# A change to a kernel

A Trainium2 kernel in Tile for eight cores. Each change is traced through the code before it is run; then its result is given, and at the end why.

## The inputs

From the reference program:

~~~python
D_MODEL = 1024
BATCH = 1
SEQ = 512
DEPTH = 1
CHUNK = 64
Q_BLOCK = 128
SB_HEADS = 8
SB_HEAD_DIM = 64
SB_WIDTH = SB_HEADS * SB_HEAD_DIM
RET_HEADS = 4
RET_KEY_DIM = 128
RET_VALUE_DIM = 128
RET_QK_WIDTH = RET_HEADS * RET_KEY_DIM
RET_V_WIDTH = RET_HEADS * RET_VALUE_DIM
D_FF = 4 * D_MODEL
RMS_EPS = 1e-6
GN_EPS = 1e-5
ROPE_BASE = 10000.0
SPLIT_SIZES = (SB_WIDTH, SB_WIDTH, SB_WIDTH,
               RET_QK_WIDTH, RET_QK_WIDTH, RET_V_WIDTH, RET_V_WIDTH,
               D_MODEL, D_MODEL)
SPLIT_POINTS = tuple(int(p) for p in np.cumsum(SPLIT_SIZES)[:-1])
W_IN_COLS = int(sum(SPLIT_SIZES))
kernel_name = "sandwich_macaron_stickbreak_retention_hybrid"
_drawn_inputs = setup_float32
def setup_float32(seed: int = 0) -> dict:
    key = jax.random.key(0)
    ks = jax.random.split(key, 20)
    def dense(k, fan_in, fan_out):
        return jax.random.normal(k, (DEPTH, fan_in, fan_out), jnp.float32) * fan_in ** -0.5
    def gain(k):
        return 1.0 + 0.02 * jax.random.normal(k, (DEPTH, D_MODEL), jnp.float32)
    return {
        "x": jax.random.normal(ks[0], (BATCH, SEQ, D_MODEL), jnp.float32),
        "g_ffn1_pre": gain(ks[1]),
        "g_ffn1_post": gain(ks[2]),
        "w_ffn1_gate": dense(ks[3], D_MODEL, D_FF),
        "w_ffn1_up": dense(ks[4], D_MODEL, D_FF),
        "w_ffn1_down": dense(ks[5], D_FF, D_MODEL),
        "g_mix_pre": gain(ks[6]),
        "w_in": dense(ks[7], D_MODEL, W_IN_COLS),
        "w_proj_sb": dense(ks[8], SB_WIDTH, D_MODEL),
        "w_proj_ret": dense(ks[9], RET_V_WIDTH, D_MODEL),
        "w_out": dense(ks[10], D_MODEL, D_MODEL),
        "g_mix_post": gain(ks[11]),
        "g_ffn2_pre": gain(ks[12]),
        "g_ffn2_post": gain(ks[13]),
        "w_ffn2_gate": dense(ks[14], D_MODEL, D_FF),
        "w_ffn2_up": dense(ks[15], D_MODEL, D_FF),
        "w_ffn2_down": dense(ks[16], D_FF, D_MODEL),
    }
def setup_float32(seed=0):
    import zlib
    import numpy as np
    out = dict(_drawn_inputs(seed))
    spreads = {}
    factors = {'g_ffn1_pre': 2.904,
     'g_ffn1_post': 4.391,
     'g_mix_post': 11.022,
     'g_ffn2_pre': 19.849,
     'g_ffn2_post': 33.831}
    for name, (base, spread) in spreads.items():
        noise = np.random.default_rng([zlib.crc32(name.encode()), seed]).standard_normal(out[name].shape)
        drawn = base * np.exp(spread * noise) if base else spread * noise
        out[name] = __import__('jax').numpy.asarray(drawn.astype(out[name].dtype))
    for name, factor in factors.items():
        out[name] = (out[name] * factor).astype(out[name].dtype)
    return out
def setup_inputs():
    return {k: jnp.asarray(v).astype(jnp.bfloat16) for k, v in setup_float32(0).items()}
~~~

## The kernel

This version passes the check below. Lines that stand in the diff are not repeated here, as marked.

~~~python
from contextlib import ExitStack
import ml_dtypes
import numpy as np
import concourse.bass as bass
from concourse import mybir
BF = mybir.dt.bfloat16
F32 = mybir.dt.float32
AF = mybir.ActivationFunctionType
OP = mybir.AluOpType
M8 = ("core_a", "core_b", "hbm")
GROUPS = [list(range(8))]
# ... lines 12 to 17 stand in the diff
    return {
        "w_ffn1_gate": col, "w_ffn1_up": col, "w_ffn1_down": row,
        "w_ffn2_gate": col, "w_ffn2_up": col, "w_ffn2_down": row,
        "w_proj_sb": col, "w_proj_ret": col, "w_out": row,
    }
def _tables():
    bf = ml_dtypes.bfloat16
    p = np.arange(128)
    ident = np.eye(128)
    rot = np.zeros((128, 128))
    rot[np.arange(64) + 64, np.arange(64)] = -1.0
    rot[np.arange(64), np.arange(64) + 64] = 1.0
    hide = np.where(p[None, :] >= p[:, None], -1e30, 0.0)
    sel = np.zeros((128, 2, 32))
    for q2 in range(2):
        sel[p, q2, q2 * 16 + p % 16] = 1.0
    small = np.concatenate([rot, hide, sel.reshape(128, -1)], 1)
    grp = (p[:, None] % 16 == p[None, :] % 16).astype(np.float32) / 1024.0
    pos = np.arange(512)
    inv = 10000.0 ** (-(np.arange(64) / 64.0))
    ang = inv[:, None] * pos[None, :]
    cos = np.concatenate([np.cos(ang)] * 2, 0)
    sin = np.concatenate([np.sin(ang)] * 2, 0)
    per = np.zeros((8, 128, 256 + NB * 384))
    for core in range(8):
        head, par = core // 2, core % 2
        lg = np.log(1.0 - 2.0 ** (-5.0 - head))
        c = np.arange(64)
        for w in range(4):
            d = (3 - w) * 128 + par * 64 + c[None, :] - p[:, None]
            per[core, :, w * 64:(w + 1) * 64] = np.where(d >= 0, np.exp(np.maximum(d, 0) * lg), 0.0)
        for t in range(NB):
            b = 256 + t * 384
            qp = t * 128 + par * 64 + c
            kp = t * 128 + p
            sc = 128.0 ** -0.5
            per[core, :, b:b + 192] = np.concatenate([cos[:, qp], cos[:, kp] * sc], 1)
            per[core, :, b + 192:b + 384] = np.concatenate([sin[:, qp], sin[:, kp] * sc], 1)
    return ident.astype(bf), small.astype(bf), grp, per.astype(bf)
def kernel(tc, ins, outs):
    nc = tc.nc
    ident_np, small_np, grp_np, per_np = _tables()
    ident_d = nc.inline_tensor(ident_np, name="kident")
    small_d = nc.inline_tensor(small_np, name="ksmall")
    grp_d = nc.inline_tensor(grp_np, name="kgrp")
    per_d = nc.inline_tensor(per_np, name="kper")
    pid = nc.sync.partition_id()
    par64 = (nc.vector.partition_id() % 2) * 64
    hd128 = (pid // 2) * 128
    sb64 = pid * 64
# ... lines 68 to 76 stand in the diff
            if after is not None:
                tc.add_manual_dep(
                    d.ins, after.ins.name,
                    mybir.DependencyInfo(mybir.DependencyClass.Sync, mybir.DependencyReason.DATA),
                    reason="keeps loads out of the exchanges' way")
            return d
        xt = [cst.tile([128, 1024], BF, name=f"xt{t}") for t in range(NB)]
        xrows = ins["x"][0].rearrange("(t p) d -> t p d", p=128)
        load(xt[0][:], xrows[0])
        ident_t = cst.tile([128, 128], BF, name="ident")
# ... lines 87 to 100 stand in the diff
        for t in range(NB):
            nc.gpsimd.memset(left[:, t, (t + 1) * 128:(t + 1) * 128 + 1], 1.0)
        def ffn_weights(i):
            wg = [cst.tile([128, 2, 512], BF, name=f"wg{i}_{c}") for c in range(4)]
            wu = [cst.tile([128, 2, 512], BF, name=f"wu{i}_{c}") for c in range(4)]
            wd = [cst.tile([128, 2, 1024], BF, name=f"wd{i}_{c}", tag=f"wd{c}") for c in range(2)]
            g = ins[f"w_ffn{i}_gate"][0].rearrange("(c k p) f -> c p k f", c=4, p=128)
            u = ins[f"w_ffn{i}_up"][0].rearrange("(c k p) f -> c p k f", c=4, p=128)
            d = ins[f"w_ffn{i}_down"][0].rearrange("(c k p) f -> c p k f", c=2, p=128)
            def gu(c, after=None):
                load(wg[c][:], g[c], after)
                load(wu[c][:], u[c])
            def down(c, after=None):
                load(wd[c][:], d[c], after)
            return (wg, wu, wd), gu, down
        W = {}
        W[1], gu1, down1 = ffn_weights(1)
        W[2], gu2, down2 = ffn_weights(2)
        for c in range(4):
            gu1(c)
        load(xt[2][:], xrows[2])
        for c in range(2):
            down1(c)
        load(xt[3][:], xrows[3])
        win = ins["w_in"][0].rearrange("(k p) f -> p k f", p=128)
        wsb = cst.tile([128, 8, 128], BF, name="wsb")
        wv = cst.tile([128, 8, 192], BF, name="wv")
        wqr = cst.tile([128, 8, 128], BF, name="wqr")
        wkr = cst.tile([128, 8, 128], BF, name="wkr")
        wgr = cst.tile([128, 8, 128], BF, name="wgr")
        wgt = cst.tile([128, 8, 2, 128], BF, name="wgt")
        per = cst.tile([128, per_np.shape[2]], BF, name="per")
        decay = per[:, 0:256].rearrange("p (w c) -> p w c", w=4)
        wps = cst.tile([128, 8, 128], BF, name="wps")
        wpr = cst.tile([128, 4, 128], BF, name="wpr")
        wo = cst.tile([128, 1024], BF, name="wo")
        small = cst.tile([128, small_np.shape[1]], BF, name="small")
        rot, hide = small[:, 0:128], small[:, 128:256]
        sel = small[:, 256:320].rearrange("p (q m) -> p q m", q=2)
        grp = cst.tile([128, 128], F32, name="grp")
        gpost = cst.tile([128, 3, 128], BF, name="gpost")
        xown = cst.tile([128, NB, 128], BF, name="xown")
        xv = ins["x"][0].rearrange("(t S s) (q c) -> S q s t c", t=NB, S=8, q=8)
        def own(*qs):
            for q in qs:
                load(xown[q * 16:(q + 1) * 16], xv[bass.ds(pid, 1), q].squeeze(0))
        load(wsb[:, :, 0:64], win[:, :, bass.ds(sb64, 64)])
        load(small[:], small_d[:, :])
        load(wsb[:, :, 64:128], win[:, :, bass.ds(sb64 + 512, 64)])
        load(grp[:], grp_d[:, :])
        for j, n in enumerate(("g_ffn1_post", "g_mix_post", "g_ffn2_post")):
            load(gpost[:, j, :], ins[n][0].rearrange("(q c) -> q c", q=8).unsqueeze(1).broadcast_to([8, 16, 128]))
        load(wkr[:], win[:, :, bass.ds(hd128 + 2048, 128)])
        own(0, 1, 2)
        load(wqr[:], win[:, :, bass.ds(hd128 + 1536, 128)])
        own(3, 4, 5)
        load(wv[:, :, 0:64], win[:, :, bass.ds(sb64 + 1024, 64)])
        own(6, 7)
        def loads_1(a):
            load(wv[:, :, 64:192], win[:, :, bass.ds(hd128 + 2560, 128)], a)
            load(per[:], per_d[bass.ds(pid, 1)].squeeze(0))
        def loads_2(a):
            load(wgr[:], win[:, :, bass.ds(hd128 + 3072, 128)], a)
        def loads_3(a):
            load(wgt[:, :, 0, :], win[:, :, bass.ds(pid * 128 + 3584, 128)], a)
            load(wgt[:, :, 1, :], win[:, :, bass.ds(pid * 128 + 4608, 128)])
        def loads_4(a):
            ps_v = ins["w_proj_sb"][0].rearrange("(r d) c -> d r c", d=64)
            load(wps[0:64], ps_v, a)
            load(wps[64:128], ps_v)
# ... lines 171 to 188 stand in the diff
        def exchange(src, view=lambda a: a, **kw):
            i = len(used)
            used.append(i)
# ... lines 192 to 517 stand in the diff
~~~

## The check

Each version is built for the chip and then run in the instruction-level simulator with its race detector on. The run must end, and the outputs must be finite and agree with the reference within bounds. A version can fail by a data race, a semaphore race, a deadlock, NaN or inf, wrong values, a read of memory that it has not written, or a refusal by the build. The simulator fills memory that was never written with NaN and refuses most reads of bytes that still belong to an earlier tile. Tile gives a tile its slot at its first write; tiles of one tag take their slots in the order in which the code first writes them, while other ready work may be reordered; a deadlock over slots is found when the kernel is built.

## Change 1, to the kernel above

~~~diff
--- before.py
+++ after.py
@@ -12,6 +12,17 @@
 RMS_EPS = 1e-6
 GN_EPS = 1e-5
 NB = 4
+ORDER = (
+    "nrm.0 nrm.1 pt.0 pt.0 h.0 pt.1 pt.1 h.0 h.0 h.0 h.1 h.0 h.0 h.1 h.0 nrm.2 h.0 h.1 h.1 h.1 nrm.3 "
+    "gains.0 h.1 pt.2 h.1 d.0 h.1 e.0 pt.3 pt.3 d.1 pt.2 e.1 h.2 h.3 h.2 h.2 h.2 h.3 s.0 h.2 h.2 r.0 h.2 "
+    "h.3 s.1 h.2 L1.0 h.3 q.0 h.3 r.1 h.3 h.3 h.3 p.0 d.2 e.2 q.1 L2.0 d.3 e.3 p.1 pq.0 L3.0 L4.0 L5.0 "
+    "L6.0 L7.0 L8.0 L9.0 L10.0 L11.0 s.2 z.0 r.2 pv.0 kq.0 s.3 pq.1 q.2 wt.0 r.3 pp.0 z.1 pr.0 kq.1 pv.1 "
+    "q.3 rs.0 pr.1 wt.1 ga.0 ga.1 gb.1 pp.1 gb.0 p.2 r2.0 p.3 rs.1 r2.1 po.0 po.1 pq.2 pq.3 gb.3 z.2 kq.2 "
+    "z.3 kq.3 pv.3 pr.2 pv.2 pr.3 gb.2 pp.3 pm.1 wt.2 ga.2 pp.2 ga.3 wt.3 pm.0 po2.1 rs.3 rs.2 po2.0 r2.3 "
+    "r2.2 s.1 r.1 po.3 s.0 po.2 r.0 q.1 pm.3 p.1 pm.2 q.0 po2.3 po2.2 p.0 h.1 h.1 h.1 h.1 h.1 h.1 s.2 h.1 "
+    "h.1 r.2 h.0 h.0 h.0 h.0 h.0 q.2 h.0 s.3 h.0 h.0 r.3 p.2 d.1 e.1 d.0 q.3 e.0 h.2 h.2 p.3 h.2 h.2 h.2 "
+    "h.2 h.2 s.0 h.2 h.3 h.3 fin.0 s.1 h.3 h.3 h.3 d.2 e.2 fin.1 h.3 h.3 h.3 d.3 s.2 e.3 fin.2 s.3 fin.3"
+).split()
 def input_shard_spec():
     col = (None, None, M8)
     row = (None, M8, None)
@@ -68,9 +79,9 @@
     with ExitStack() as es:
         cst = es.enter_context(tc.sbuf_pool(name="cst", bufs=1))
         wk = es.enter_context(tc.sbuf_pool(name="wk", bufs=2))
-        psA = es.enter_context(tc.psum_pool(name="psA", bufs=4))
-        psD = es.enter_context(tc.psum_pool(name="psD", bufs=2))
-        psS = es.enter_context(tc.psum_pool(name="psS", bufs=2))
+        ps = es.enter_context(tc.psum_pool(name="ps", bufs=8))
+        def bank(shape, dt=F32):
+            return ps.tile(shape, dt, name="bank", tag="bank")
         es.enter_context(tc.manual_schedule(engines={mybir.EngineType.PE, mybir.EngineType.SP}))
         def load(out, in_, after=None):
             d = nc.sync.dma_start(out=out, in_=in_)
@@ -87,14 +98,14 @@
         load(ident_t[:], ident_d[:, :])
         ident = ident_t[:]
         load(xt[1][:], xrows[1])
-        gr = cst.tile([24, 128], BF, name="gr")
-        for j, n in enumerate(("g_ffn1_pre", "g_mix_pre", "g_ffn2_pre")):
-            nc.scalar.dma_start(out=gr[j * 8:(j + 1) * 8, :], in_=ins[n][0].rearrange("(k p) -> k p", p=128))
         heat = cst.tile([128, 128], BF, name="heat")
         nc.vector.memset(heat[:], 0.0)
         warm = cst.tile([128, 1], F32, name="warm")
         nc.vector.memset(warm[:], 0.0)
         nc.scalar.activation(warm[:], warm[:], AF.Sigmoid)
+        gr = cst.tile([24, 128], BF, name="gr")
+        for j, n in enumerate(("g_ffn1_pre", "g_mix_pre", "g_ffn2_pre")):
+            nc.scalar.dma_start(out=gr[j * 8:(j + 1) * 8, :], in_=ins[n][0].rearrange("(k p) -> k p", p=128))
         nh = cst.tile([128, 1], F32, name="nh")
         nc.gpsimd.memset(nh[:], -0.5)
         left = cst.tile([128, NB, 513], F32, name="left")
@@ -171,18 +182,19 @@
         def loads_5(a):
             load(wpr[:], ins["w_proj_ret"][0].rearrange("(r d) c -> d r c", d=128), a)
             load(wo[:], ins["w_out"][0])
-        dummy = psS.tile([128, 512], F32, name="dummy", tag="S")
+        pe = []
+        def mm(*a, **k):
+            pe[:] = [nc.tensor.matmul(*a, **k)]
+        def tr(*a):
+            pe[:] = [nc.tensor.transpose(*a)]
+        dummy = bank([128, 512])
         for _ in range(34):
-            nc.tensor.matmul(dummy[:, 0:128], lhsT=heat[:], rhs=heat[:], start=True, stop=True)
-        gps = psS.tile([128, 24], BF, name="gps", tag="S")
-        nc.tensor.transpose(gps[:], gr[:], ident[0:24, 0:24])
+            mm(dummy[:, 0:128], lhsT=heat[:], rhs=heat[:], start=True, stop=True)
+        gps = bank([128, 24], BF)
+        tr(gps[:], gr[:], ident[0:24, 0:24])
         gpre = cst.tile([128, 3, 8], F32, name="gpre")
         nc.scalar.copy(gpre[:], gps[:].rearrange("p (j k) -> p j k", j=3))
         gph = cst.tile([128, 3, 128], F32, name="gph")
-        def rstd_of(ms):
-            r = wk.tile([128, 1], F32, name="rstd", tag="rstd", bufs=4)
-            nc.gpsimd.tensor_tensor(r[0:ms.shape[0]], ms, nh[0:ms.shape[0]], OP.pow)
-            return r
         land = [cst.tile([128, 1024], BF, name=f"land{i}") for i in range(7 * NB)]
         cc = es.enter_context(tc.collective(replica_groups=GROUPS, shared_outs=[a[:] for a in land], sems=7 * NB))
         used = []
@@ -192,326 +204,318 @@
             inc = cc.remote_dma_broadcast_einops(view(land[i][:]), src, remote_sem=cc.sems[i], **kw)
             cc.wait_inc(cc.sems[i], inc, acquire=[view(land[i][:])])
             return view(land[i][:])
-        MM = 0.066
-        def first_norm(t, box):
-            ss = wk.tile([128, 2], F32, name="ss2", tag="ss2", bufs=4)
-            junk = wk.tile([128, 1024], BF, name="junk", tag="junk")
-            nc.scalar.activation(junk[:, 0:512], xt[t][:, 0:512], AF.Square, accum_out=ss[:, 0:1])
-            nc.vector.scalar_tensor_tensor(junk[:, 512:], xt[t][:, 512:], 1.0, xt[t][:, 512:], OP.mult, OP.mult,
-                                           accum_out=ss[:, 1:2])
-            ms = wk.tile([128, 1], F32, name="ms", tag="ms", bufs=4)
-            me = wk.tile([128, 1], F32, name="me", tag="me", bufs=4)
-            nc.vector.tensor_scalar(me[:], ss[:, 1:2], 1.0 / 1024, RMS_EPS, OP.mult, OP.add)
-            nc.vector.scalar_tensor_tensor(ms[:], ss[:, 0:1], 1.0 / 1024, me[:], OP.mult, OP.add)
-            r = rstd_of(ms[:])
-            hTs = []
-            for h in range(2):
-                hb = wk.tile([128, 512], BF, name="hb", tag="hb", bufs=4)
-                nc.vector.tensor_scalar(hb[:], xt[t][:, h * 512:(h + 1) * 512], r[:], None, OP.mult)
-                pt = psD.tile([128, 4, 128], BF, name="pt", tag="D")
+        def tmp(name, shape, dt=F32, bufs=2):
+            return wk.tile(shape, dt, name=name, tag=name, bufs=bufs)
+        def rstd_of(ms):
+            r = tmp("rstd", [128, 1], bufs=4)
+            nc.gpsimd.tensor_tensor(r[0:ms.shape[0]], ms, nh[0:ms.shape[0]], OP.pow)
+            return r
+        ksall = cst.tile([64, 512], BF, name="ksall")
+        krall = cst.tile([128, 512], BF, name="krall")
+        vall = cst.tile([128, NB, 192], BF, name="vall")
+        def mean_square(t, split):
+            ss = tmp("ss2", [128, 2], bufs=4)
+            junk = tmp("junk", [128, 1024], BF)
+            ms = tmp("ms", [128, 1], bufs=4)
+            if split:
+                nc.scalar.activation(junk[:, 0:512], xt[t][:, 0:512], AF.Square, accum_out=ss[:, 0:1])
+                nc.vector.scalar_tensor_tensor(junk[:, 512:], xt[t][:, 512:], 1.0, xt[t][:, 512:], OP.mult, OP.mult,
+                                               accum_out=ss[:, 1:2])
+                me = tmp("me", [128, 1], bufs=4)
+                nc.vector.tensor_scalar(me[:], ss[:, 1:2], 1.0 / 1024, RMS_EPS, OP.mult, OP.add)
+                nc.vector.scalar_tensor_tensor(ms[:], ss[:, 0:1], 1.0 / 1024, me[:], OP.mult, OP.add)
+            else:
+                nc.scalar.activation(junk[:], xt[t][:], AF.Square, accum_out=ss[:, 0:1])
+                nc.vector.tensor_scalar(ms[:], ss[:, 0:1], 1.0 / 1024, RMS_EPS, OP.mult, OP.add)
+            return ms
+        class Block:
+            def __init__(self, t):
+                self.t = t
+            def nrm(self):
+                t = self.t
+                r = rstd_of(mean_square(t, t == 0)[:])
+                self.hb = []
+                for h in range(2):
+                    hb = tmp("hb", [128, 512], BF, bufs=4)
+                    nc.vector.tensor_scalar(hb[:], xt[t][:, h * 512:(h + 1) * 512], r[:], None, OP.mult)
+                    self.hb.append(hb)
+                self.hT = []
+            def pt(self):
+                h = len(self.hT)
+                pt = bank([128, 4, 128], BF)
                 for k in range(4):
-                    nc.tensor.transpose(pt[:, k, :], hb[:, k * 128:(k + 1) * 128], ident)
+                    tr(pt[:, k, :], self.hb[h][:, k * 128:(k + 1) * 128], ident)
                 hT = wk.tile([128, 4, 128], BF, name="hT1", tag=f"hT1_{h}", bufs=3)
                 g = gpre[:, 0, 4 * h:4 * h + 4].unsqueeze(2)
                 nc.vector.tensor_tensor(hT[:], pt[:], g.broadcast_to([128, 4, 128]), OP.mult)
-                hTs.append(hT)
-            box.append(lambda k: hTs[k // 4][:, k % 4, :])
-            yield 8 * MM, 1.0
-        def ffn(i, rhs, box, outer_k=False):
-            wg, wu, wd = W[i]
-            act = wk.tile([128, 4, 128], BF, name="act", tag="act")
-            def mm(ps, m, j, k):
-                w = (wg, wu)[j][k // 2]
-                nc.tensor.matmul(ps[:, m % 2, j, :], lhsT=w[:, k % 2, m * 128:(m + 1) * 128], rhs=rhs(k),
-                                 start=(k == 0 and (not outer_k or (m % 2 == 0 and j == 0))), stop=(k == 7),
-                                 skip_group_check=outer_k)
-            def evac(ps, b):
-                sg = wk.tile([128, 2, 128], BF, name="sg", tag="sg")
-                nc.scalar.activation(sg[:], ps[:, :, 0, :], AF.Sigmoid)
-                sw = wk.tile([128, 2, 128], F32, name="sw", tag="sw")
-                nc.vector.tensor_tensor(sw[:], sg[:], ps[:, :, 0, :], OP.mult)
-                nc.vector.tensor_tensor(act[:, 2 * b:2 * b + 2, :], sw[:], ps[:, :, 1, :], OP.mult)
-            def gu_tile():
-                return psA.tile([128, 2, 2, 128], F32, name="gu", tag="A")
-            if outer_k:
-                ps = [gu_tile(), gu_tile()]
-                for c in range(4):
-                    for m in range(4):
+                self.hT.append(hT)
+                self.rhs = lambda k: self.hT[k // 4][:, k % 4, :]
+                self.ffn = 1
+                self.step = 0
+            def mm(self, gu, m, j, k, outer):
+                w = W[self.ffn][j][k // 2]
+                mm(gu[:, m % 2, j, :], lhsT=w[:, k % 2, m * 128:(m + 1) * 128], rhs=self.rhs(k),
+                                 start=(k == 0 and (not outer or (m % 2 == 0 and j == 0))), stop=(k == 7),
+                                 skip_group_check=outer)
+            def evac(self, gu):
+                sg = tmp("sg", [128, 2, 128], BF)
+                nc.scalar.activation(sg[:], gu[:, :, 0, :], AF.Sigmoid)
+                sw = tmp("sw", [128, 2, 128])
+                nc.vector.tensor_tensor(sw[:], sg[:], gu[:, :, 0, :], OP.mult)
+                act = tmp("act", [128, 2, 128], BF, bufs=4)
+                nc.vector.tensor_tensor(act[:], sw[:], gu[:, :, 1, :], OP.mult)
+                self.act.append(act)
+            def h(self):
+                i, self.step = self.step, self.step + 1
+                if i == 0:
+                    self.act, self.gu = [], []
+                if self.ffn == 1 and self.t < 2:
+                    c, b = divmod(i, 2)
+                    if c == 0:
+                        self.gu.append(bank([128, 2, 2, 128]))
+                    for m in (2 * b, 2 * b + 1):
                         for j in range(2):
                             for k in (2 * c, 2 * c + 1):
-                                mm(ps[m // 2], m, j, k)
-                        if c == 3 and m % 2:
-                            evac(ps[m // 2], m // 2)
-                    yield 16 * MM, (1.1 if c == 3 else 1.6 - 16 * MM)
-            else:
-                for b in range(2):
-                    ps1 = gu_tile()
-                    for m in (2 * b, 2 * b + 1):
-                        for j in range(2):
-                            for k in range(8):
-                                mm(ps1, m, j, k)
-                        if m % 2:
-                            evac(ps1, b)
-                        yield 16 * MM, (1.1 if m == 3 else 0)
-            src = wk.tile([128, 1024], BF, name="src", tag="src")
-            for n in range(2):
-                pd = psD.tile([128, 512], F32, name="pd", tag="D")
+                                self.mm(self.gu[b], m, j, k, True)
+                    if c == 3:
+                        self.evac(self.gu[b])
+                else:
+                    m, j = divmod(i, 2)
+                    if i % 4 == 0:
+                        self.gu.append(bank([128, 2, 2, 128]))
+                    for k in range(8):
+                        self.mm(self.gu[-1], m, j, k, False)
+                    if i % 4 == 3:
+                        self.evac(self.gu[-1])
+            def drain(self, n, pd):
+                if n == 0:
+                    self.src = tmp("src", [128, 1024], BF)
+                    nc.scalar.copy(self.src[:, 0:512], pd[:])
+                else:
+                    nc.vector.tensor_copy(self.src[:, 512:], pd[:])
+                    self.rcv = exchange(self.src[:], rearrange="R (S s) f -> S (R s) f")
+            def down(self, n):
+                pd = bank([128, 512])
                 for k in range(4):
-                    nc.tensor.matmul(pd[:], lhsT=act[:, k, :], rhs=wd[k // 2][:, k % 2, n * 512:(n + 1) * 512],
+                    mm(pd[:], lhsT=self.act[k // 2][:, k % 2, :],
+                                     rhs=W[self.ffn][2][k // 2][:, k % 2, n * 512:(n + 1) * 512],
                                      start=(k == 0), stop=(k == 3))
-                drain(src[:, n * 512:(n + 1) * 512], pd, n)
-                if n == 1:
-                    box.append(a2a(src))
-                yield 16 * MM, (3.2 if n else 0)
-        def drain(dst, pd, n):
-            if n == 0:
-                nc.scalar.copy(dst, pd[:])
-            else:
-                nc.vector.tensor_copy(dst, pd[:])
-        def a2a(src):
-            return exchange(src[:], rearrange="R (S s) f -> S (R s) f")
-        def stat(src, pcol, eps):
-            junk = wk.tile([128, 128], BF, name="junk2", tag="junk2")
-            ss = wk.tile([128, 1], F32, name="ss", tag="ss", bufs=4)
-            nc.scalar.activation(junk[:], src, AF.Square, accum_out=ss[:])
-            nc.tensor.matmul(pcol, lhsT=grp[:], rhs=ss[:], start=True, stop=True)
-            ms = wk.tile([128, 1], F32, name="ms", tag="ms", bufs=4)
-            nc.vector.tensor_scalar(ms[:], pcol, eps, None, OP.add)
-            return rstd_of(ms[:])
-        def residual(rcv, j, eps, xprev, odt, box, hook=None):
-            ps = psS.tile([128, 512], F32, name="sum", tag="S")
-            for q2 in range(2):
-                for g in range(4):
-                    q = 2 * g + q2
-                    last = nc.tensor.matmul(ps[32 * g:32 * g + 32, 0:128], lhsT=sel[:, q2, :],
-                                            rhs=rcv[:, q * 128:(q + 1) * 128], start=(q2 == 0), stop=(q2 == 1),
-                                            tile_position=(0, 32 * g))
-            if hook:
-                hook(last)
-            yield 4 * MM, 0.6
-            r = stat(ps[:, 0:128], ps[:, 128:129], eps)
-            t1 = wk.tile([128, 128], F32, name="t1", tag="t1")
-            nc.vector.scalar_tensor_tensor(t1[:], ps[:, 0:128], r[:], gph[:, j, :], OP.mult, OP.mult)
-            xn = wk.tile([128, 128], odt, name="xn", tag=f"xn{j}", bufs=4)
-            nc.vector.tensor_tensor(xn[:], t1[:], xprev, OP.add)
-            box.append(xn)
-            yield MM, 2.0
-        def to_all(xn, j, box, hook=None):
-            ps = psS.tile([128, 512], F32, name="st2", tag="S")
-            r = stat(xn[:], ps[:, 0:1], RMS_EPS)
-            hb = wk.tile([128, 128], BF, name="hb2", tag="hb2")
-            nc.vector.tensor_scalar(hb[:], xn[:], r[:], None, OP.mult)
-            yield MM, 1.1
-            pt = psS.tile([128, 8, 16], BF, name="pt2", tag="S")
-            nc.tensor.transpose(pt[:].rearrange("p k r -> p (k r)"), hb[:], ident)
-            mine = wk.tile([128, 8, 16], BF, name="mine", tag="mine")
-            last = nc.vector.tensor_tensor(mine[:], pt[:], gpre[:, j, :].unsqueeze(2).broadcast_to([128, 8, 16]),
-                                           OP.mult)
-            every = exchange(mine[:], view=lambda a: a.rearrange("p (R k r) -> p R k r", R=8, k=8),
-                             repeat="R p k r -> S p R k r")
-            if hook:
-                hook(last)
-            box.append(every)
-            yield MM, 2.8
-        ksall = cst.tile([64, 512], BF, name="ksall")
-        krall = cst.tile([128, 512], BF, name="krall")
-        vall = cst.tile([128, NB, 192], BF, name="vall")
-        projected = set()
-        def project(t, every, S):
-            rhs = lambda k: every[:, :, k, :]
-            hs = wk.tile([128, 8, 128], BF, name="hs", tag="hs")
-            nc.vector.tensor_copy(hs[:].rearrange("p k (R s) -> p R k s", R=8), every[:])
-            hq = wk.tile([128, 8, 64], BF, name="hq", tag="hq")
-            nc.vector.tensor_copy(hq[:], hs[:, :, bass.ds(par64, 64)])
-            pq = psA.tile([128, 128], F32, name="pq", tag="A")
-            for k in range(8):
-                nc.tensor.matmul(pq[:], lhsT=wsb[:, k, :], rhs=rhs(k), start=(k == 0), stop=(k == 7))
-            S["qs"] = qs = wk.tile([64, 128], BF, name="qs", tag="qs")
-            nc.scalar.mul(qs[:], pq[0:64, :], 0.125)
-            nc.vector.tensor_copy(ksall[:, t * 128:(t + 1) * 128], pq[64:128, :])
-            yield 8 * MM, 0
-            pqk = psA.tile([128, 192], F32, name="pqk", tag="A")
-            for k in range(8):
-                nc.tensor.matmul(pqk[:, 64:192], lhsT=wkr[:, k, :], rhs=rhs(k), start=(k == 0), stop=(k == 7))
-            for k in range(8):
-                nc.tensor.matmul(pqk[:, 0:64], lhsT=wqr[:, k, :], rhs=hq[:, k, :], start=(k == 0), stop=(k == 7))
-            raw = wk.tile([128, 192], BF, name="raw", tag="raw")
-            nc.scalar.copy(raw[:], pqk[:])
-            b = 256 + t * 384
-            c1 = wk.tile([128, 192], F32, name="c1", tag="c1")
-            nc.vector.tensor_tensor(c1[:], pqk[:], per[:, b:b + 192], OP.mult)
-            yield 12 * MM, 0
-            pv = psA.tile([128, 192], F32, name="pv", tag="A")
-            for k in range(8):
-                nc.tensor.matmul(pv[:], lhsT=hs[:, k, :], rhs=wv[:, k, :], start=(k == 0), stop=(k == 7))
-            nc.scalar.copy(vall[:, t, :], pv[:])
-            pp = psA.tile([128, 192], F32, name="pp", tag="A")
-            nc.tensor.matmul(pp[:], lhsT=rot, rhs=raw[:], start=True, stop=True)
-            c2 = wk.tile([128, 192], F32, name="c2", tag="c2")
-            nc.vector.tensor_tensor(c2[:], pp[:], per[:, b + 192:b + 384], OP.mult)
-            S["qr"] = qr = wk.tile([128, 64], BF, name="qr", tag="qr")
-            nc.vector.tensor_tensor(qr[:], c1[:, 0:64], c2[:, 0:64], OP.add)
-            nc.vector.tensor_tensor(krall[:, t * 128:(t + 1) * 128], c1[:, 64:192], c2[:, 64:192], OP.add)
-            projected.add(t)
-            yield 14 * MM, 0
-            pr = psA.tile([64, 128], F32, name="pr", tag="A")
-            for k in range(8):
-                nc.tensor.matmul(pr[:], lhsT=hq[:, k, :], rhs=wgr[:, k, :], start=(k == 0), stop=(k == 7))
-            tg = wk.tile([64, 128], F32, name="tg", tag="tg")
-            nc.scalar.activation(tg[:], pr[:], AF.Sigmoid)
-            S["sg"] = sgr = wk.tile([64, 128], F32, name="sgr", tag="sgr")
-            nc.vector.tensor_tensor(sgr[:], tg[:], pr[:], OP.mult)
-            yield 8 * MM, 0.3
-        def gates(t, every, S):
-            pg = psA.tile([128, 2, 128], F32, name="pg", tag="A")
-            for j in range(2):
+                self.drain(n, pd)
+            def d(self):
+                self.down(0)
+            def e(self):
+                self.down(1)
+            def stat(self, src, pcol):
+                junk = tmp("junk2", [128, 128], BF)
+                ss = tmp("ss", [128, 1], bufs=4)
+                nc.scalar.activation(junk[:], src, AF.Square, accum_out=ss[:])
+                self.ss, self.pcol = ss, pcol
+            def rstd(self):
+                mm(self.pcol, lhsT=grp[:], rhs=self.ss[:], start=True, stop=True)
+                ms = tmp("ms", [128, 1], bufs=4)
+                nc.vector.tensor_scalar(ms[:], self.pcol, RMS_EPS, None, OP.add)
+                return rstd_of(ms[:])
+            def s(self):
+                self.sum = bank([128, 512])
+                for q2 in range(2):
+                    for g in range(4):
+                        q = 2 * g + q2
+                        mm(self.sum[32 * g:32 * g + 32, 0:128], lhsT=sel[:, q2, :],
+                                         rhs=self.rcv[:, q * 128:(q + 1) * 128], start=(q2 == 0), stop=(q2 == 1),
+                                         tile_position=(0, 32 * g))
+                self.stat(self.sum[:, 0:128], self.sum[:, 128:129])
+            def residual(self, j, odt):
+                r = self.rstd()
+                t1 = tmp("t1", [128, 128])
+                nc.vector.scalar_tensor_tensor(t1[:], self.sum[:, 0:128], r[:], gph[:, j, :], OP.mult, OP.mult)
+                xn = tmp("xn", [128, 128], odt, bufs=4)
+                nc.vector.tensor_tensor(xn[:], t1[:], xown[:, self.t, :] if j == 0 else self.x[:], OP.add)
+                self.x = xn
+            def r(self):
+                self.residual(self.stage, F32)
+                self.st = bank([128, 1])
+                self.stat(self.x[:], self.st[:])
+            def q(self):
+                r = self.rstd()
+                self.hx = tmp("hb2", [128, 128], BF)
+                nc.vector.tensor_scalar(self.hx[:], self.x[:], r[:], None, OP.mult)
+            def p(self):
+                pt = bank([128, 8, 16], BF)
+                tr(pt[:].rearrange("p k r -> p (k r)"), self.hx[:], ident)
+                mine = tmp("mine", [128, 8, 16], BF)
+                g = gpre[:, self.stage + 1, :].unsqueeze(2)
+                nc.vector.tensor_tensor(mine[:], pt[:], g.broadcast_to([128, 8, 16]), OP.mult)
+                self.every = exchange(mine[:], view=lambda a: a.rearrange("p (R k r) -> p R k r", R=8, k=8),
+                                      repeat="R p k r -> S p R k r")
+                every = self.every
+                self.rhs = lambda k: every[:, :, k, :]
+                self.stage += 1
+                self.ffn = 2
+                self.step = 0
+            def fin(self):
+                self.residual(2, BF)
+                t = self.t
+                xall = exchange(self.x[:], view=lambda a: a.rearrange("p (q c) -> p q c", q=8),
+                                repeat="R (q s) c -> S (R s) q c", sizes={"s": 16})
+                nc.sync.dma_start(out=outs[0][0, t * 128:(t + 1) * 128, :], in_=xall.rearrange("p q c -> p (q c)"))
+            def pq(self):
+                t = self.t
+                self.hs = tmp("hs", [128, 8, 128], BF)
+                nc.vector.tensor_copy(self.hs[:].rearrange("p k (R s) -> p R k s", R=8), self.every)
+                self.hq = tmp("hq", [128, 8, 64], BF)
+                nc.vector.tensor_copy(self.hq[:], self.hs[:, :, bass.ds(par64, 64)])
+                pq = bank([128, 128])
                 for k in range(8):
-                    nc.tensor.matmul(pg[:, j, :], lhsT=wgt[:, k, j, :], rhs=every[:, :, k, :],
-                                     start=(k == 0), stop=(k == 7))
-            S["gate"] = gate = wk.tile([128, 2, 128], F32, name="gate", tag="gate", bufs=3)
-            nc.scalar.activation(gate[:], pg[:], AF.Sigmoid)
-            yield 16 * MM, 0.4
-        def attend(t, every, S):
-            n = (t + 1) * 128
-            z = psA.tile([128, 512], F32, name="z", tag="A")
-            nc.tensor.matmul(z[:, 0:n], lhsT=S["qs"][:], rhs=ksall[:, 0:n], start=True, stop=False,
-                             skip_group_check=True)
-            nc.tensor.matmul(z[:, n - 128:n], lhsT=ident, rhs=hide, start=False, stop=True, skip_group_check=True)
-            keep = wk.tile([128, 512], F32, name="keep", tag="keep")
-            nc.scalar.activation(keep[:, 0:n], z[:, 0:n], AF.Sigmoid, scale=-1.0)
-            take = wk.tile([128, 512], BF, name="take", tag="take")
-            nc.scalar.activation(take[:, 0:n], z[:, 0:n], AF.Sigmoid)
-            lf = left[:, t, :]
-            nc.vector.tensor_tensor_scan(lf[:, 0:n][:, ::-1], keep[:, 0:n][:, ::-1], keep[:, 0:n][:, ::-1],
-                                         1.0, OP.mult, OP.bypass)
-            w = wk.tile([128, 512], BF, name="w", tag="w")
-            nc.vector.tensor_tensor(w[:, 0:n], take[:, 0:n], lf[:, 1:n + 1], OP.mult)
-            prs = psA.tile([128, t + 1, 64], F32, name="prs", tag="A")
-            for i in range(t + 1):
-                nc.tensor.matmul(prs[:, i, :], lhsT=krall[:, i * 128:(i + 1) * 128], rhs=S["qr"][:],
-                                 start=True, stop=True)
-            sd = wk.tile([128, t + 1, 64], BF, name="sd", tag="sd")
-            nc.vector.tensor_tensor(sd[:], prs[:], decay[:, 3 - t:4, :], OP.mult)
-            yield (1.5 * t + 2.5) * MM, 0
-            yield from gates(t, every, S)
-            pr2 = psD.tile([64, 128], F32, name="pr2", tag="D")
-            for i in range(t + 1):
-                nc.tensor.matmul(pr2[:], lhsT=sd[:, i, :], rhs=vall[:, i, 64:192], start=(i == 0), stop=(i == t))
-            st = wk.tile([64, 6], F32, name="bn", tag="bn")
-            nc.vector.bn_stats(st[:], pr2[:])
-            mv = wk.tile([64, 2], F32, name="mv", tag="mv")
-            nc.vector.bn_aggr(mv[:], st[:])
-            ve = wk.tile([64, 1], F32, name="ve", tag="ve")
-            nc.vector.tensor_scalar(ve[:], mv[:, 1:2], GN_EPS, None, OP.add)
-            r = rstd_of(ve[:])
-            on = wk.tile([64, 128], F32, name="on", tag="on")
-            nc.vector.tensor_scalar(on[:], pr2[:], mv[:, 0:1], r[0:64], OP.subtract, OP.mult)
-            orow = wk.tile([64, 128], BF, name="orow", tag="orow")
-            nc.vector.tensor_tensor(orow[:], on[:], S["sg"][:], OP.mult)
-            yield (t + 1) * MM, 1.0 + 0.6 * t
-            wt = psS.tile([128, 4, 128], BF, name="wt", tag="S")
-            for i in range(t + 1):
-                nc.tensor.transpose(wt[:, i, :], w[:, i * 128:(i + 1) * 128], ident)
-            wT = wk.tile([128, 4, 128], BF, name="wT", tag="wT")
-            nc.scalar.copy(wT[:, 0:t + 1, :], wt[:, 0:t + 1, :])
-            yield (t + 1) * MM, 0.6
-            om = wk.tile([128, 128], BF, name="om", tag="om")
-            po = psD.tile([128, 64], F32, name="po", tag="D")
-            for i in range(t + 1):
+                    mm(pq[:], lhsT=wsb[:, k, :], rhs=self.rhs(k), start=(k == 0), stop=(k == 7))
+                self.qs = tmp("qs", [64, 128], BF, bufs=4)
+                nc.scalar.mul(self.qs[:], pq[0:64, :], 0.125)
+                nc.vector.tensor_copy(ksall[:, t * 128:(t + 1) * 128], pq[64:128, :])
+            def kq(self):
+                pqk = bank([128, 192])
+                for k in range(8):
+                    mm(pqk[:, 64:192], lhsT=wkr[:, k, :], rhs=self.rhs(k), start=(k == 0), stop=(k == 7))
+                for k in range(8):
+                    mm(pqk[:, 0:64], lhsT=wqr[:, k, :], rhs=self.hq[:, k, :], start=(k == 0),
+                                     stop=(k == 7))
+                self.raw = tmp("raw", [128, 192], BF)
+                nc.scalar.copy(self.raw[:], pqk[:])
+                b = 256 + self.t * 384
+                self.c1 = tmp("c1", [128, 192])
+                nc.vector.tensor_tensor(self.c1[:], pqk[:], per[:, b:b + 192], OP.mult)
+            def pv(self):
+                pv = bank([128, 192])
+                for k in range(8):
+                    mm(pv[:], lhsT=self.hs[:, k, :], rhs=wv[:, k, :], start=(k == 0), stop=(k == 7))
+                nc.scalar.copy(vall[:, self.t, :], pv[:])
+            def pp(self):
+                t = self.t
+                pp = bank([128, 192])
+                mm(pp[:], lhsT=rot, rhs=self.raw[:], start=True, stop=True)
+                c2 = tmp("c2", [128, 192])
+                b = 256 + t * 384
+                nc.vector.tensor_tensor(c2[:], pp[:], per[:, b + 192:b + 384], OP.mult)
+                self.qr = tmp("qr", [128, 64], BF, bufs=4)
+                nc.vector.tensor_tensor(self.qr[:], self.c1[:, 0:64], c2[:, 0:64], OP.add)
+                nc.vector.tensor_tensor(krall[:, t * 128:(t + 1) * 128], self.c1[:, 64:192], c2[:, 64:192], OP.add)
+            def pr(self):
+                pr = bank([64, 128])
+                for k in range(8):
+                    mm(pr[:], lhsT=self.hq[:, k, :], rhs=wgr[:, k, :], start=(k == 0), stop=(k == 7))
+                tg = tmp("tg", [64, 128])
+                nc.scalar.activation(tg[:], pr[:], AF.Sigmoid)
+                self.sg = tmp("sgr", [64, 128], bufs=4)
+                nc.vector.tensor_tensor(self.sg[:], tg[:], pr[:], OP.mult)
+            def gate(self, j):
+                pg = bank([128, 128])
+                for k in range(8):
+                    mm(pg[:], lhsT=wgt[:, k, j, :], rhs=self.every[:, :, k, :], start=(k == 0),
+                                     stop=(k == 7))
+                gate = tmp(f"gate{j}", [128, 128], bufs=4)
+                nc.scalar.activation(gate[:], pg[:], AF.Sigmoid)
+                return gate
+            def ga(self):
+                self.g0 = self.gate(0)
+            def gb(self):
+                self.g1 = self.gate(1)
+            def z(self):
+                t = self.t
+                n = (t + 1) * 128
+                z = bank([128, 512])
+                mm(z[:, 0:n], lhsT=self.qs[:], rhs=ksall[:, 0:n], start=True, stop=False,
+                                 skip_group_check=True)
+                mm(z[:, n - 128:n], lhsT=ident, rhs=hide, start=False, stop=True, skip_group_check=True)
+                keep = tmp("keep", [128, 512])
+                nc.scalar.activation(keep[:, 0:n], z[:, 0:n], AF.Sigmoid, scale=-1.0)
+                take = tmp("take", [128, 512], BF)
+                nc.scalar.activation(take[:, 0:n], z[:, 0:n], AF.Sigmoid)
+                lf = left[:, t, :]
+                nc.vector.tensor_tensor_scan(lf[:, 0:n][:, ::-1], keep[:, 0:n][:, ::-1], keep[:, 0:n][:, ::-1],
+                                             1.0, OP.mult, OP.bypass)
+                self.w = tmp("w", [128, 512], BF)
+                nc.vector.tensor_tensor(self.w[:, 0:n], take[:, 0:n], lf[:, 1:n + 1], OP.mult)
+            def wt(self):
+                t = self.t
+                wt = bank([128, 4, 128], BF)
+                for i in range(t + 1):
+                    tr(wt[:, i, :], self.w[:, i * 128:(i + 1) * 128], ident)
+                self.wT = tmp("wT", [128, 4, 128], BF)
+                nc.scalar.copy(self.wT[:, 0:t + 1, :], wt[:, 0:t + 1, :])
+            def rs(self):
+                t = self.t
+                prs = bank([128, t + 1, 64])
+                for i in range(t + 1):
+                    mm(prs[:, i, :], lhsT=krall[:, i * 128:(i + 1) * 128], rhs=self.qr[:],
+                                     start=True, stop=True)
+                self.sd = tmp("sd", [128, 4, 64], BF)
+                nc.vector.tensor_tensor(self.sd[:, 0:t + 1], prs[:], decay[:, 3 - t:4, :], OP.mult)
+            def r2(self):
+                t = self.t
+                pr2 = bank([64, 128])
+                for i in range(t + 1):
+                    mm(pr2[:], lhsT=self.sd[:, i, :], rhs=vall[:, i, 64:192], start=(i == 0), stop=(i == t))
+                st = tmp("bn", [64, 6])
+                nc.vector.bn_stats(st[:], pr2[:])
+                mv = tmp("mv", [64, 2])
+                nc.vector.bn_aggr(mv[:], st[:])
+                ve = tmp("ve", [64, 1])
+                nc.vector.tensor_scalar(ve[:], mv[:, 1:2], GN_EPS, None, OP.add)
+                r = rstd_of(ve[:])
+                on = tmp("on", [64, 128])
+                nc.vector.tensor_scalar(on[:], pr2[:], mv[:, 0:1], r[0:64], OP.subtract, OP.mult)
+                self.orow = tmp("orow", [64, 128], BF)
+                nc.vector.tensor_tensor(self.orow[:], on[:], self.sg[:], OP.mult)
+            def po(self):
+                t = self.t
+                om = tmp("om", [128, 128], BF)
+                po = bank([128, 64])
+                for i in range(t + 1):
+                    for u in range(2):
+                        mm(po[u * 64:(u + 1) * 64, :], lhsT=vall[:, i, 0:64],
+                                         rhs=self.wT[:, i, u * 64:(u + 1) * 64], start=(i == 0), stop=(i == t),
+                                         tile_position=(0, u * 64))
+                nc.scalar.copy(om[:, 0:64], po[:])
+                pt = bank([128, 64], BF)
+                tr(pt[:], self.orow[:], ident[0:64, 0:64])
+                nc.vector.tensor_copy(om[:, 64:128], pt[:])
+                self.oall = exchange(om[:], view=lambda a: a.rearrange("p (R f) -> p R f", R=8),
+                                     repeat="R p f -> S p R f")
+            def pm(self):
+                oall = self.oall
+                pm = [bank([128, 64]) for _ in range(2)]
+                for r in range(8):
+                    for u in range(2):
+                        mm(pm[u][:], lhsT=wps[u * 64:(u + 1) * 64, r, :],
+                                         rhs=oall[u * 64:(u + 1) * 64, r, 0:64], start=(r == 0), stop=(r == 7),
+                                         tile_position=(u * 64, 0))
+                pr = bank([128, 128])
+                for d in range(4):
+                    mm(pr[:], lhsT=wpr[:, d, :], rhs=oall[:, 2 * d:2 * d + 2, 64:128],
+                                     start=(d == 0), stop=(d == 3))
+                mg = tmp("mg", [128, 2, 128])
                 for u in range(2):
-                    nc.tensor.matmul(po[u * 64:(u + 1) * 64, :], lhsT=vall[:, i, 0:64],
-                                     rhs=wT[:, i, u * 64:(u + 1) * 64], start=(i == 0), stop=(i == t),
-                                     tile_position=(0, u * 64))
-            nc.scalar.copy(om[:, 0:64], po[:])
-            pt = psS.tile([128, 64], BF, name="pto", tag="S")
-            nc.tensor.transpose(pt[:], orow[:], ident[0:64, 0:64])
-            nc.vector.tensor_copy(om[:, 64:128], pt[:])
-            S["oall"] = exchange(om[:], view=lambda a: a.rearrange("p (R f) -> p R f", R=8),
-                                 repeat="R p f -> S p R f")
-            yield (t + 2) * MM, 3.0
-        def merge(S, box):
-            oall = S["oall"]
-            pm = [psA.tile([128, 256], F32, name="pm", tag="A") for _ in range(2)]
-            for r in range(8):
-                for u in range(2):
-                    nc.tensor.matmul(pm[u][:, 0:64], lhsT=wps[u * 64:(u + 1) * 64, r, :],
-                                     rhs=oall[u * 64:(u + 1) * 64, r, 0:64], start=(r == 0), stop=(r == 7),
-                                     tile_position=(u * 64, 0))
-            pr = psA.tile([128, 128], F32, name="pmr", tag="A")
-            for d in range(4):
-                nc.tensor.matmul(pr[:], lhsT=wpr[:, d, :], rhs=oall[:, 2 * d:2 * d + 2, 64:128],
-                                 start=(d == 0), stop=(d == 3))
-            mg = wk.tile([128, 2, 128], F32, name="mg", tag="mg")
-            gate = S["gate"]
-            for u in range(2):
-                nc.vector.tensor_tensor(mg[:, 0, u * 64:(u + 1) * 64], gate[:, 0, u * 64:(u + 1) * 64],
-                                        pm[u][:, 0:64], OP.mult)
-            nc.vector.tensor_tensor(mg[:, 1, :], gate[:, 1, :], pr[:], OP.mult)
-            m = wk.tile([128, 128], BF, name="m", tag="m")
-            nc.vector.tensor_tensor(m[:], mg[:, 0, :], mg[:, 1, :], OP.add)
-            yield 8 * MM, 1.0
-            src = wk.tile([128, 1024], BF, name="src", tag="src")
-            for n in range(2):
-                pd = psD.tile([128, 512], F32, name="pd", tag="D")
-                nc.tensor.matmul(pd[:], lhsT=m[:], rhs=wo[:, n * 512:(n + 1) * 512], start=True, stop=True)
-                drain(src[:, n * 512:(n + 1) * 512], pd, n)
-            box.append(a2a(src))
-            yield 8 * MM, 3.2
-        def finish(t, x3):
-            xall = exchange(x3[:], view=lambda a: a.rearrange("p (q c) -> p q c", q=8),
-                            repeat="R (q s) c -> S (R s) q c", sizes={"s": 16})
-            nc.sync.dma_start(out=outs[0][0, t * 128:(t + 1) * 128, :], in_=xall.rearrange("p q c -> p (q c)"))
-        def gu_at(c):
-            return lambda a: gu2(c, a)
-        def down_at(c):
-            return lambda a: down2(c, a)
-        hooks = {(0, 0): loads_1, (0, 1): loads_2, (1, 0): loads_3, (1, 1): loads_4, (2, 0): loads_5,
-                 (2, 1): gu_at(0), (3, 0): gu_at(1), (3, 1): gu_at(2), (0, 2): gu_at(3), (1, 2): down_at(0),
-                 (0, 3): down_at(1)}
-        stage = [0] * NB
-        tiny = [False] * NB
-        def block(t):
-            b, r, x, e, S = [], [], [], [], {}
-            yield from first_norm(t, b)
-            yield from ffn(1, b[0], r, outer_k=(t < 2))
-            stage[t] = 1
-            tiny[t] = True
-            yield from residual(r[0], 0, RMS_EPS, xown[:, t, :], F32, x, hooks.get((t, 0)))
-            yield from to_all(x[0], 1, e, hooks.get((t, 1)))
-            tiny[t] = False
-            yield from project(t, e[0], S)
-            while t and (t - 1) not in projected:
-                yield 0, 0.3
-            yield from attend(t, e[0], S)
-            stage[t] = 2
-            yield from merge(S, r)
-            stage[t] = 3
-            tiny[t] = True
-            yield from residual(r[1], 1, RMS_EPS, x[0][:], F32, x, hooks.get((t, 2)))
-            yield from to_all(x[1], 2, e, hooks.get((t, 3)))
-            tiny[t] = False
-            yield from ffn(2, lambda k: e[1][:, :, k, :], r)
-            tiny[t] = True
-            yield from residual(r[2], 2, RMS_EPS, x[1][:], BF, x)
-            finish(t, x[2])
-        gens = [block(t) for t in range(NB)]
-        ready = [0.0, 0.5, 9.0, 9.0]
-        now = 0.0
-        scaled = False
-        live = set(range(NB))
-        while live:
-            can = [t for t in live if ready[t] <= now + 0.05]
-            if can:
-                t = min(can, key=lambda t: (not tiny[t], stage[t], t))
-            else:
-                t = min(live, key=lambda t: (ready[t], t))
-            got = next(gens[t], None)
-            if got is None:
-                live.remove(t)
-                continue
-            if not scaled:
-                scaled = True
+                    nc.vector.tensor_tensor(mg[:, 0, u * 64:(u + 1) * 64], self.g0[:, u * 64:(u + 1) * 64],
+                                            pm[u][:], OP.mult)
+                nc.vector.tensor_tensor(mg[:, 1, :], self.g1[:], pr[:], OP.mult)
+                self.m = tmp("m", [128, 128], BF)
+                nc.vector.tensor_tensor(self.m[:], mg[:, 0, :], mg[:, 1, :], OP.add)
+            def po2(self):
+                for n in range(2):
+                    pd = bank([128, 512])
+                    mm(pd[:], lhsT=self.m[:], rhs=wo[:, n * 512:(n + 1) * 512], start=True, stop=True)
+                    self.drain(n, pd)
+            stage = 0
+        loads = {
+            "L1": loads_1, "L2": loads_2, "L3": loads_3, "L4": loads_4, "L5": loads_5,
+            "L6": lambda a: gu2(0, a), "L7": lambda a: gu2(1, a), "L8": lambda a: gu2(2, a),
+            "L9": lambda a: gu2(3, a), "L10": lambda a: down2(0, a), "L11": lambda a: down2(1, a),
+        }
+        blocks = [Block(t) for t in range(NB)]
+        for item in ORDER:
+            name, t = item.split(".")
+            if name in loads:
+                loads[name](pe[-1])
+            elif name == "gains":
                 for j, f in ((0, 0.5), (1, 1.0), (2, 0.5)):
                     nc.gpsimd.tensor_scalar(gph[:, j, :], gpost[:, j, :], f, None, OP.mult)
-            now = max(now, ready[t]) + got[0]
-            ready[t] = now + got[1]
+            else:
+                getattr(blocks[int(t)], name)()
~~~

### Trace

1. Inventory, in diff order.
 - Hunk 1 adds `ORDER`, a static list of items `name.t`.
 - Hunk 2 merges psA (4), psD (2) and psS (2) into one pool `ps`, tag "bank", `bufs=8`.
 - Hunk 3 moves the `gr` loads below the `warm` activation.
 - Hunk 4 adds wrappers `mm` and `tr` that keep the last PE instruction in `pe`, and moves `dummy` and `gps` to banks.
 - Hunk 5 replaces the generators by `class Block`. Temporaries go through `tmp(name, ...)` with `tag=name`. Tags touched include `act` (now [128,2,128], 4), `xn` (4, no stage in the tag), `qs`, `qr`, `sgr` (4), and `gate0`/`gate1` (4). The loads are keyed L1 to L11.

2. Name resolution. Does `mm(...)` inside the method `mm` call itself? Class scope does not enclose methods, so the bare name resolves to the kernel's `mm`, and `self.mm` is the method. Locals such as `pq`, `pm`, `z`, `pr` are bound inside their own method. Attributes (`x`, `w`, `wT`, `hx`, `st`, `sum`, `g0`, `m`) do not shadow any method called later. This closes.

3. Item counts. `h.0` runs 1, 4, 6, 7, 8 before `d.0`. `h.1` has 5 in the first line and 3 in the second, then `d.1`. `h.2` reaches 7 in line two and 8 in line three, and `h.3` reaches 8 before `d.2`. In the second FFN `h.1` and `h.0` each give 8 before `d.1` and `d.0`, `h.2` gives 8 before `d.2`, and `h.3` gives 2+3+3=8 before `d.3`. `self.step` is reset by `p`. Each `evac` therefore falls on the right step.

4. PSUM banks. Can eight slots run out on the in-order PE? The first tiles are dummy, gps, pt, pt, gu0a, pt, pt, gu0b, gu1a, gu1b. At most four `gu` banks are held across items, with short transients beside them. `st` is created in `r`, but its first write is the matmul in `q`, so it holds nothing in between. `sum` holds one bank from `s` to `r`. In the second FFN one `gu` is held next to a `sum` or two. Eight suffice. Each tile is a whole bank, so two engines on different tiles do not share a bank, the collision case that the Trainium skill's PSUM page describes.

5. SBUF tags, two-slot ones. `hb` (4): `nrm.2` and `nrm.3` follow the `pt.0` and `pt.1` pairs, so slots come free. `hT1_0` (3): the fourth tile waits for `h.0` to end, and it has ended. `act`: four tiles, and the next pair follows `d`/`e` of an earlier block. `raw`/`c1`: `kq.2 kq.3` come after `pp.0` and `pp.1`. `hs`/`hq`: `pq.2` follows `pv.0`, `pr.0`. `w`: `z.2`, `z.3` follow `wt.0`, `wt.1`. `m`: `pm.1 pm.0 po2.1 po2.0`, two live. `hb2`: `q.2`, `q.3`, then `p.2`, `p.3`, two live.

6. Data order. `z.1` needs `ksall` from `pq.0`, `pq.1`, both earlier. `rs.3` comes after `pp.2`, and `r2.3` after `pv.2`. `pm.1` follows `po.1`. `s.1` of stage 1 follows `po2.1`. Each reads what an earlier item wrote.

7. Loads. `L1.0` waits on `pe[-1]`, a PE instruction already written; `wgr` (L2) is consumed by `pr.0`, later. `down2` reuses tags `wd0`, `wd1`, whose first-FFN readers end with `e.3`, ahead of `L10.0`. No cycle appears here.

8. Tag `xn`. The writer is `xn = tmp("xn", [128, 128], odt, bufs=4)`, filled by `nc.vector.tensor_tensor(xn[:], t1[:], xown[:, self.t, :] if j == 0 else self.x[:], OP.add)`, then `self.x = xn`. The removed line had `tag=f"xn{j}"`, one set of four slots per stage. Now all three stages share four. How many are live when stage 1 begins?
 - Stage 0 calls: `r.0` (line two), `r.1` (line three), `r.2` and `r.3` (line four). That makes xn #1 to #4, for blocks 0, 1, 2, 3, and all four slots are taken.
 - Readers of each: the Square in `r`, the scaling in `q`, and, last, the `self.x[:]` operand of the same block's stage-1 residual.
 - The first stage-1 call is `r.1` in line seven, after `s.1`. It asks for xn #5.

9. Does any of #1 to #4 come free before #5 is first written? Block 0's is read in `r.0` of line seven, which itself writes #6. Blocks 2 and 3 are read in `r.2` and `r.3`, which write #7 and #8. Block 1's is read by the very instruction that writes #5. A tile is released only after all its accessors, and first writes of one tag follow code order. So #5 waits for a release of #1 to #4, #2 waits for the instruction writing #5, and #1, #3, #4 wait for instructions writing #6 to #8, which come behind #5.

10. Could reordering of free work break the cycle? `q` and `p` of all blocks can finish, but the remaining reader of each tile is a residual that itself needs a slot. Only one tile is ever read in place by its own successor, and source and destination are different tiles with different slots. Five tiles are needed at minimum and the tag has four. The cycle stands on every schedule.

11. Remaining places. `gate0`/`gate1`, `qs`, `qr`, `sgr` have four slots for four blocks used once each, so they close. `ss` (4) holds at most one per block, because `r`'s matmul frees the old one before the new Square. `src` (2) is freed by the exchange. The mixed dtype of `xn` takes the larger size, which is harmless.

12. Weighing. The only fault found is the cyclic wait over the four `xn` slots, certain and independent of timing. It is expected to be met when the kernel is built, as a slot deadlock at the first stage-1 residual of block 1, before any value is computed.

Verdict before the run: it deadlocks (chance of passing: 4 in 100).

### Result

The version deadlocked.

~~~text
concourse.bass_interp.DeadlockException: Deadlock detected!
Tile xn_1539 (needed by I-1540, InstTensorTensor from kernel.py::332) is waiting for a slot of tag 'xn' (without tag= or offset=, a tile's tag is its name) of pool 'wk' (bufs=4); all of that tag's slots are held by xn_655, xn_742, xn_889, xn_972.
If the tiles on a line above must be live at the same time, raise bufs= for their tag or give some of them another tag.
Core 0, ins I-1544, InstActivation from kernel.py::311 deadlocked waiting for instruction I-1540, InstTensorTensor from kernel.py::332 to complete in instruction I-1544
Core 0, ins I-1572, InstActivation from kernel.py::311 deadlocked waiting for instruction I-1544, InstActivation from kernel.py::311 to start in instruction I-1572
Core 0, ins I-1587, InstMatmult from kernel.py::187 deadlocked waiting for instruction I-1572, InstActivation from kernel.py::311 to complete in instruction I-1587
Core 0, ins I-1589, InstTensorScalarPtr from kernel.py::316 deadlocked waiting for instruction I-1572, InstActivation from kernel.py::311 to complete in instruction I-1589
Core 0, ins I-1589, InstTensorScalarPtr from kernel.py::316 deadlocked waiting for instruction I-1587, InstMatmult from kernel.py::187 to complete in instruction I-1589
Core 0, ins I-1591, InstTensorTensor from kernel.py::211 deadlocked waiting for instruction I-1589, InstTensorScalarPtr from kernel.py::316 to complete in instruction I-1591
Core 0, ins I-1593, InstTensorScalarPtr from kernel.py::330 deadlocked waiting for instruction I-1572, InstActivation from kernel.py::311 to complete in instruction I-1593
Core 0, ins I-1593, InstTensorScalarPtr from kernel.py::330 deadlocked waiting for instruction I-1591, InstTensorTensor from kernel.py::211 to complete in instruction I-1593
Core 0, ins I-1593, InstTensorScalarPtr from kernel.py::330 deadlocked waiting for instruction I-1589, InstTensorScalarPtr from kernel.py::316 to start in instruction I-1593
[cut]
~~~

## Trying a fix

Step 9 found it: `xn_1539`, first written by I-1540, is its tile #5, asked for by the `r.1` after line seven's `s.1`. The holders `xn_655`, `xn_742`, `xn_889` and `xn_972` are #1 to #4. A fifth slot supplies step 10's minimum.

~~~diff
--- before.py
+++ after.py
@@ -329,5 +329,5 @@
                 t1 = tmp("t1", [128, 128])
                 nc.vector.scalar_tensor_tensor(t1[:], self.sum[:, 0:128], r[:], gph[:, j, :], OP.mult, OP.mult)
-                xn = tmp("xn", [128, 128], odt, bufs=4)
+                xn = tmp("xn", [128, 128], odt, bufs=5)
                 nc.vector.tensor_tensor(xn[:], t1[:], xown[:, self.t, :] if j == 0 else self.x[:], OP.add)
                 self.x = xn
~~~

With five slots, #5 takes the spare one and its write releases #2, whose slot serves #6; each later residual likewise releases its predecessor, through `fin`. The new risk is space: the printed tiles add up to about 211,328 bytes per partition, and one slot adds 512, under about 212,800. Three tags of four would add 3,072 and pass that total. What remains is a second fault hidden behind the first; the other tags and the banks were recounted and close. Chance of passing: 88 in 100.

The patched version passed the check.

The run confirms that a fifth `xn` slot ends the deadlock and that no second fault was hidden behind it; the patched version was not run on a chip. The patch cures the fault, adds no order and gives up 512 bytes per partition. Three stages still share a tag. The forecast's space totals and its rejection of three tags of four were not tested. The code shows no other place to mend.

## Why change 1 failed

The rule that decides is in the stated rules of the check: a tile takes its slot at its first write, and tiles of one tag are first written in the order in which the code writes them. The second stage's `r.1` is the fifth such write, and it needs a free slot while it still reads tile #2. The other three tiles wait for residuals that each need a slot of the same tag too, so with four slots no order of these residuals would free one. Before the change, `tag=f"xn{j}", bufs=4` gave each stage its own four slots, so source and destination never competed.

On a chip. The build stops while the instructions are being ordered, so no program exists and nothing reaches a chip.

The trace in hindsight. Steps 8 and 9 decided it and hold. Step 10 is false in "Only one tile is ever read in place by its own successor": `self.x[:]` makes all four tiles operands of their own successors, none in place. Its minimum of five tiles stands, and the patched version passed with exactly five. The recounts of `h` items in step 3, and of slots in steps 4, 5 and 11, hold. The failing run does not test the banks or loads in steps 4 and 7; the patched version, with the same banks and loads, passed the check.

To carry over. When a rewrite drops a stage index from a tile tag, count the tiles of that tag live at the first next-stage write, including the source that the writing instruction itself reads, against `bufs`.
